# A change to a kernel

A Trainium2 kernel in raw Bass for eight cores. Each change is traced through the code before it is run; then its result is given, and at the end why.

## The inputs

From the reference program:

~~~python
D_MODEL = 1024
BATCH = 8
SEQ = 2048
DEPTH = 4
DEC_BATCH = 128
DEC_SEQ = 8
PAST_LEN = 16384
PAGE_SIZE = 128
E_MIX = 2 * D_MODEL
HEAD_DIM = 128
W_A = 6 * HEAD_DIM
W_B = 4 * HEAD_DIM
W_C = E_MIX - W_A - W_B
N_HEADS_A = W_A // HEAD_DIM
CHUNK = 128
POOL_WINDOWS = (2, 4, 8, 16)
N_POOL_GROUPS = len(POOL_WINDOWS)
POOL_GW = W_B // N_POOL_GROUPS
POOL_BUF = max(POOL_WINDOWS) - 1
CONV_W = 3
CONV_BUF = CONV_W - 1
EPS = 1e-6
IN_WIDTHS = (W_A, W_A, W_A, W_B, W_B, W_C, W_C, W_C, W_C)
IN_TOTAL = sum(IN_WIDTHS)
IN_SPLITS = tuple(int(s) for s in np.cumsum(IN_WIDTHS)[:-1])
kernel_name = "hymba_style_gmlp_pool_shortconv_decode_step"
def setup_inputs(seed: int = 0) -> dict:
    key = jax.random.key(seed)
    ks = jax.random.split(key, 16)
    f = jnp.float32
    nrm = lambda k, s: jax.random.normal(k, s, dtype=f)
    return {
        "x_prompt": nrm(ks[0], (BATCH, SEQ, D_MODEL)),
        "x_sample": nrm(ks[1], (DEC_BATCH, DEC_SEQ, D_MODEL)),
        "state_pool": nrm(ks[2], (DEPTH, DEC_BATCH, POOL_BUF, W_B)),
        "state_conv": nrm(ks[3], (DEPTH, DEC_BATCH, CONV_BUF, W_C)) * 0.5,
        "pre_norm_g": 1.0 + 0.05 * nrm(ks[4], (DEPTH, D_MODEL)),
        "w_in": nrm(ks[5], (DEPTH, D_MODEL, IN_TOTAL)) * D_MODEL ** -0.5,
        "v_norm_g": 1.0 + 0.05 * nrm(ks[6], (DEPTH, W_A)),
        "w_spatial": nrm(ks[7], (DEPTH, N_HEADS_A, CHUNK, CHUNK)) * CHUNK ** -0.5,
        "b_spatial": 1.0 + 0.1 * nrm(ks[8], (DEPTH, N_HEADS_A, CHUNK)),
        "w_pool_group": nrm(ks[9], (DEPTH, N_POOL_GROUPS, POOL_GW, POOL_GW)) * POOL_GW ** -0.5,
        "pool_scale": 1.0 + 0.1 * nrm(ks[10], (DEPTH, W_B)),
        "conv_w": nrm(ks[11], (DEPTH, CONV_W, W_C)) * CONV_W ** -0.5,
        "w_out": nrm(ks[12], (DEPTH, E_MIX, D_MODEL)) * E_MIX ** -0.5,
        "post_norm_g": 1.0 + 0.05 * nrm(ks[13], (DEPTH, D_MODEL)),
    }
~~~

## The kernel

This version passes the check below. Parts that the changes do not touch are left out, as marked.

~~~python
import numpy as np
from contextlib import ExitStack
import concourse.bass as bass
import concourse.mybir as mybir
from concourse.bass_utils import run_bass_kernel_spmd
F32 = mybir.dt.float32
BF16 = mybir.dt.bfloat16
AF = mybir.ActivationFunctionType
ALU = mybir.AluOpType
DEPTH = 4
D = 1024
SEQ = 2048
NCORE = 8
SB = 16
ST = 8
WA, WB, WC = 768, 512, 768
EIN = 6400
EPS = 1e-6
OFF_U, OFF_V, OFF_ZA, OFF_P, OFF_ZB, OFF_XC, OFF_BG, OFF_CG, OFF_ZC = (
    0, 768, 1536, 2304, 2816, 3328, 4096, 4864, 5632)
POOL_W = (2, 4, 8, 16)
GROUPS = [
# ... lines 23 to 26 left out
GT = 6
GTOK = GT * 128
NSLOT = 17
NSCR = 10
NX = 4
NHI = 3
NHO = 2
NT = 17
# ... lines 35 to 37 left out
PH = 16
# ... lines 39 to 46 left out
    icnt = np.zeros((128, 4, PH), np.float32)
# ... lines 48 to 51 left out
def _w_order():
    out = [(("p", gi), OFF_P + gi * 128, 128) for gi in range(4)]
    out += [("v0", OFF_V, 512), ("v1", OFF_V + 512, 256)]
    for h in range(6):
        out += [(("za", h), OFF_ZA + h * 128, 128), (("u", h), OFF_U + h * 128, 128)]
        if h < 4:
            out.append((("zb", h), OFF_ZB + h * 128, 128))
    for c in range(6):
        for n, o in (("zc", OFF_ZC), ("cg", OFF_CG), ("xc", OFF_XC), ("bg", OFF_BG)):
            out.append(((n, c), o + c * 128, 128))
    return out
W_ORDER = _w_order()
W_READ = []
# ... lines 65 to 70 left out
    def __init__(self):
        self.w = None
        self.r = {}
class Q:
    def __init__(self, h, sem, is_pe=False):
        self.h = h
        self.sem = sem
        self.count = 0
        self.waited = {}
        self.is_pe = is_pe
class DSem:
    def __init__(self, sem, shared=False):
        self.sem = sem
        self.count = 0
        if shared:
            SHARED[id(sem)] = self
SHARED = {}
def toks_of(rs):
    out = []
    for r in rs:
        if r.w is not None:
            out.append(r.w)
        out.extend(r.r.values())
    return out
def emit(q, fn, reads=(), writes=(), dsem=None, extra=()):
    deps = {}
    def add(tok):
        if tok is None:
            return
        s, v = tok
        k = id(s)
        if k in SHARED:
            v = SHARED[k].count
        if k not in deps or deps[k][1] < v:
            deps[k] = (s, v)
    for r in reads:
        add(r.w)
    for w in writes:
        add(w.w)
        for tok in w.r.values():
            add(tok)
    for tok in extra:
        add(tok)
    for k, (s, v) in deps.items():
        if q.is_pe and s is q.sem:
            continue
        if q.waited.get(k, 0) >= v:
            continue
        q.h.wait_ge(s, v)
        q.waited[k] = v
    ins = fn(q.h)
    if dsem is not None:
        dsem.count += 16
        ins.then_inc(dsem.sem, 16)
        tok = (dsem.sem, dsem.count)
    else:
        q.count += 1
        ins.then_inc(q.sem, 1)
        tok = (q.sem, q.count)
    for w in writes:
        w.w = tok
        w.r = {}
    for r in reads:
        k = id(tok[0])
        if k not in r.r or r.r[k][1] < tok[1]:
            r.r[k] = tok
    return tok
def build_nc():
    nc = bass.Bass("TRN2", target_bir_lowering=False)
    def din(name, shape):
        return nc.dram_tensor(name, list(shape), F32, kind="ExternalInput").ap()
    def dout(name, shape):
        return nc.dram_tensor(name, list(shape), F32, kind="ExternalOutput").ap()
# ... lines 144 to 160 left out
    icnt_d = din("icnt", [128, 4 * PH])
# ... lines 162 to 166 left out
    nsc_s = dout("nsc_s", [DEPTH, 128, 6 * 32])
    vs_o = dout("vs_o", [DEPTH, 128, WA])
    xd = nc.dram_tensor("xd", [NT, 128, D], F32).ap()
    hd = nc.dram_tensor("hd", [NT, 128, D], BF16).ap()
    with ExitStack() as es:
        E = es.enter_context
        def sb(name, shape, dt):
            return E(nc.sbuf_tensor("sb_" + name, list(shape), dt))
        PE = Q(nc.tensor, E(nc.semaphore("s_pe")), is_pe=True)
        ACT = Q(nc.scalar, E(nc.semaphore("s_act")))
        DVE = Q(nc.vector, E(nc.semaphore("s_dve")))
        POOL = Q(nc.gpsimd, E(nc.semaphore("s_pool")))
        SP = Q(nc.sync, E(nc.semaphore("s_sp")))
        all_dsems = []
        def mk_dsem(name, shared=False):
            d = DSem(E(nc.semaphore(name)), shared)
            all_dsems.append(d)
            return d
        ps = E(nc.psum_tensor("ps", [128, 4096], F32))
        bank_res = [Res() for _ in range(8)]
        cstb = sb("cstb", [128, 128], BF16)
        c32 = sb("c32", [128, C32_N, 128], F32)
        neghalf = sb("neghalf", [128, 1], F32)
        czero = sb("czero", [128, 2], F32)
        wmt = sb("wmt", [128, 6, 128], BF16)
        bdt = sb("bdt", [128, 6, 128], BF16)
        wpg = sb("wpg", [128, DEPTH * 4, 128], BF16)
        pscale = sb("pscale", [128, DEPTH * 4], F32)
        convw = sb("convw", [128, DEPTH * 6 * 3], F32)
        histc = sb("histc", [128, 6, 32], F32)
        scarry = sb("scarry", [128, 6, 32], F32)
        ccarry = sb("ccarry", [128, 6, 2], F32)
        pbs = sb("pbs", [128, 4, 23 * SB], F32)
        pbuf = sb("pbuf", [128, 4, PH + GTOK], F32)
        pw = sb("pw", [128, 2, PH + GTOK], F32)
        icnt = sb("icnt", [128, 4, PH], F32)
        stats = sb("stats", [128, 8], F32)
        pre_bc = sb("pre_bc", [128, D], F32)
        post_bc = sb("post_bc", [128, D], F32)
        vg_bc = sb("vg_bc", [128, WA], F32)
        b_bc = sb("b_bc", [128, 2, 768], F32)
        xs = sb("xs", [128, NX, D], F32)
        hout = sb("hout", [128, NHO, D], BF16)
        hT = sb("hT", [128, 8, GTOK], BF16)
        mix = sb("mix", [128, 16, GTOK], BF16)
        hin = mix[:, 12:16, :].rearrange("p k t -> p (k t)").rearrange("p (s d) -> p s d", s=NHI)
        vn = sb("vn", [128, GT, WA], BF16)
        wout = sb("wout", [128, 16, D], BF16)
        ring = sb("ring", [128, NSLOT * 1024], BF16)
        scr = sb("scr", [128, NSCR, 512], F32)
        R = {n: Res() for n in (
            "c32", "neghalf", "czero", "wmt", "bdt", "wpg", "pscale", "convw", "histc",
            "scarry", "ccarry", "icnt", "pre_bc", "post_bc", "vg_bc", "b_bc", "cid")}
        R_pbs = [Res() for _ in range(4)]
        R_pbuf = [Res() for _ in range(4)]
        R_pw = [Res(), Res()]
        R_xs = [Res() for _ in range(NX)]
        R_hin = [Res() for _ in range(NHI)]
        R_hout = [Res() for _ in range(NHO)]
        R_xd = [Res() for _ in range(NT)]
        R_hd = [Res() for _ in range(NT)]
        R_hT = [Res() for _ in range(GT)]
        R_mix = [[Res() for _ in range(2)] for _ in range(16)]
        R_vn = [Res() for _ in range(GT)]
        R_scr = [Res() for _ in range(NSCR)]
        R_stat = [Res() for _ in range(8)]
        R_wout = [Res() for _ in range(4)]
        d_setup = mk_dsem("d_setup", True)
        d_setup_sw = mk_dsem("d_setup_sw", True)
        d_cid = mk_dsem("d_cid")
        d_xs = [mk_dsem(f"d_xs{j}") for j in range(NX)]
        d_hT = [mk_dsem(f"d_hT{j}") for j in range(GT)]
        d_hout = [mk_dsem(f"d_hout{j}") for j in range(NHO)]
        d_par = {n: mk_dsem("d_" + n) for n in ("pre", "post", "vg", "b", "pbs", "histc")}
        d_pw = [mk_dsem(f"d_pw{j}") for j in range(2)]
        d_vs = mk_dsem("d_vs")
        d_nsp = mk_dsem("d_nsp", True)
        d_nsc = mk_dsem("d_nsc", True)
        d_wout = [mk_dsem(f"d_wout{i}") for i in range(4)]
        d_ring = [mk_dsem(f"d_r{i}") for i in range(16)]
        st_bank = [0]
        def alloc_banks(n=1):
            p = st_bank[0]
            if n == 2 and p % 2 == 1:
                p += 1
            if p + n > 8:
                p = 0
            st_bank[0] = p + n
            return p
        st_scr = [0]
        def alloc_scr(n=1):
            p = st_scr[0]
            if p + n > NSCR:
                p = 0
            st_scr[0] = p + n
            return p
        st_stat = [0]
        def alloc_stat():
            p = st_stat[0]
            st_stat[0] = (p + 1) % 8
            return p
        def bank(b, n=512):
            return ps[:, 512 * b:512 * b + n]
# ... lines 270 to 273 left out
        class WAlloc:
            pass
        def ring_try_alloc():
            if not pending:
                return False
            item = pending[0]
            n = item["slots"]
            pos = ring_state["pos"]
            if pos + n > NSLOT:
                if any(slot_owner[s] is not None for s in range(pos, NSLOT)):
                    return False
                pos = 0
            if any(slot_owner[s] is not None for s in range(pos, pos + n)):
                return False
            pending.pop(0)
            a = item["alloc"]
            a.slots = list(range(pos, pos + n))
            a.res = [slot_res[s] for s in a.slots]
            for s in a.slots:
                slot_owner[s] = a
            ring_state["pos"] = pos + n
            idx = ring_state["n"]
            ring_state["n"] += 1
            ds = d_ring[idx % 16]
            prev_tok = (ds.sem, ds.count) if ds.count > 0 else None
            ncols = item["ncols"]
            view = ring[:, pos * 1024:pos * 1024 + 8 * ncols].rearrange("p (k e) -> p k e", k=8)
            a.ap = view
            src = w_in[item["l"]][:, 8 * item["r0"]:8 * (item["r0"] + ncols)]
            flat = ring[:, pos * 1024:pos * 1024 + 8 * ncols]
            emit(POOL, lambda g: g.dma_start(out=flat, in_=src), writes=a.res, dsem=ds,
                 extra=[prev_tok] if prev_tok else [])
            return True
        def pump():
            while ring_try_alloc():
                pass
        def release(a):
            for s in a.slots:
                slot_owner[s] = None
            pump()
        def need(a):
            guard = 0
            while not hasattr(a, "slots"):
                assert ring_try_alloc(), "weight ring deadlock (increase NSLOT)"
                guard += 1
                assert guard < 100
            return a
        pass_list = [(g, l) for l in range(DEPTH) for g in range(len(GROUPS))]
        wsched = {}
        for (g, l) in pass_list:
            d = {}
            for name, r0, ncols in W_READ:
                a = WAlloc()
                pending.append({"alloc": a, "l": l, "r0": r0, "ncols": ncols, "slots": ncols // 128})
                d[name] = a
            wsched[(g, l)] = d
        def act(out, in_, func, reads, writes, scale=1.0, accum=None):
            kw = {}
            if accum is not None:
                kw["accum_out"] = accum
            return emit(ACT, lambda a: a.activation(out=out, in_=in_, func=func, scale=scale, **kw),
                        reads=reads, writes=writes)
        def dve_tt(out, in0, in1, op, reads, writes):
            return emit(DVE, lambda v: v.tensor_tensor(out=out, in0=in0, in1=in1, op=op),
                        reads=reads, writes=writes)
        def dve_stt(out, in0, scalar, in1, op0, op1, reads, writes):
            return emit(DVE, lambda v: v.scalar_tensor_tensor(out=out, in0=in0, scalar=scalar, in1=in1,
                                                              op0=op0, op1=op1),
                        reads=reads, writes=writes)
        def dve_copy(out, in_, reads, writes):
            return emit(DVE, lambda v: v.tensor_copy(out, in_), reads=reads, writes=writes)
        def rstd_from(si):
            col = stats[:, si:si + 1]
            emit(POOL, lambda g: g.tensor_scalar(out=col, in0=col, scalar1=EPS, scalar2=None, op0=ALU.add),
                 reads=[R_stat[si]], writes=[R_stat[si]])
            emit(POOL, lambda g: g.tensor_tensor(out=col, in0=col, in1=neghalf[:], op=ALU.pow),
                 reads=[R_stat[si], R["neghalf"]], writes=[R_stat[si]])
            return col
        st_rot = {"xs": 0, "hin": 0, "hout": 0}
        def rot(name, n):
            p = st_rot[name]
            st_rot[name] = (p + 1) % n
            return p
        def setup_loads():
            emit(SP, lambda s_: s_.dma_start(out=c32[:].rearrange("p a b -> p (a b)"), in_=cst32_d),
                 writes=[R["c32"]], dsem=d_setup)
            emit(SP, lambda s_: s_.dma_start(out=pscale[:], in_=pscale_d), writes=[R["pscale"]], dsem=d_setup)
            emit(SP, lambda s_: s_.dma_start(out=convw[:], in_=convw_d), writes=[R["convw"]], dsem=d_setup)
            emit(SP, lambda s_: s_.dma_start(out=icnt[:].rearrange("p a b -> p (a b)"), in_=icnt_d),
                 writes=[R["icnt"]], dsem=d_setup)
        def setup_pool():
            emit(POOL, lambda g_: g_.dma_start(out=cstb[:], in_=cstb_d), writes=[R["cid"]], dsem=d_cid)
            emit(POOL, lambda g_: g_.memset(neghalf[:], -0.5), writes=[R["neghalf"]])
            emit(POOL, lambda g_: g_.memset(czero[:], 0.0), writes=[R["czero"]])
            for gi in range(4):
                emit(DVE, lambda v_, gi=gi: v_.memset(pbuf[:, gi, 0:PH], 0.0), writes=[R_pbuf[gi]])
        def warm_up():
            act(stats[:, 0:1], czero[:, 0:1], AF.Square, reads=[R["czero"]], writes=[R_stat[0]])
            emit(DVE, lambda v_: v_.memset(mix[:, 0, 0:512], 0.0), writes=R_mix[0])
            fill_pe(24)
        def fill_pe(k):
            def fill(pe):
                for _ in range(k):
                    ins = pe.matmul(bank(7), lhsT=mix[:, 0, 0:128], rhs=mix[:, 0, 0:512], start=True, stop=True)
                return ins
            emit(PE, fill, reads=R_mix[0], writes=[bank_res[7]])
        def setup_wpg():
            emit(POOL, lambda g_: g_.dma_start(out=wpg[:], in_=w_pg.rearrange("l g d e -> d (l g) e")),
                 writes=[R["wpg"]], dsem=d_setup_sw)
        def stage_spatial(src, i):
            emit(SP, lambda q: q.dma_start(out=pw[:, i, 0:768], in_=src), writes=[R_pw[i]], dsem=d_pw[i])
        def mask_spatial(dst, dname, i, mask):
            dve_tt(dst[:], pw[:, i, 0:768].rearrange("p (a b) -> p a b", a=6),
                   c32[:, mask, :].unsqueeze(1).to_broadcast([128, 6, 128]), ALU.mult,
                   reads=[R_pw[i], R["c32"]], writes=[R[dname]])
        def load_sample_layer(l):
            emit(SP, lambda q: q.dma_start(out=pbs[:, :, 0:15 * SB],
                                           in_=sp_in[l].rearrange("p (g t) -> p g t", g=4)),
                 writes=R_pbs, dsem=d_par["pbs"])
            emit(SP, lambda q: q.dma_start(out=histc[:].rearrange("p c k -> p (c k)"), in_=sc_in[l]),
                 writes=[R["histc"]], dsem=d_par["histc"])
        def load_pre(l, q=SP):
            emit(q, lambda q: q.dma_start(out=pre_bc[:], in_=pre_g[l]), writes=[R["pre_bc"]], dsem=d_par["pre"])
        def load_post(l):
            emit(SP, lambda q: q.dma_start(out=post_bc[:], in_=post_g[l]), writes=[R["post_bc"]], dsem=d_par["post"])
        def load_vg(l):
            emit(SP, lambda q: q.dma_start(out=vg_bc[:], in_=v_g[l]), writes=[R["vg_bc"]], dsem=d_par["vg"])
        def load_b(l):
            emit(SP, lambda q: q.dma_start(out=b_bc[:].rearrange("p a b -> p (a b)"), in_=b_sp[l]),
                 writes=[R["b_bc"]], dsem=d_par["b"])
        def wout_piece(l, k):
            src = w_out[l].rearrange("p (k d) -> p k d", k=16)
            q4 = k // 4
            ex = toks_of([R_wout[q4]]) if k % 4 == 0 else []
            emit(POOL, lambda q: q.dma_start(out=wout[:, k, :], in_=src[:, k, :]), dsem=d_wout[q4], extra=ex)
            if k % 4 == 3:
                R_wout[q4].w = (d_wout[q4].sem, d_wout[q4].count)
                R_wout[q4].r = {}
        def load_x(l, t, q=SP):
            s = rot("xs", NX)
            if l == 0:
                src = x_s if t == 16 else x_p[t * 128:(t + 1) * 128, :]
                rd = []
            else:
                src = xd[t]
                rd = [R_xd[t]]
            emit(q, lambda q_: q_.dma_start(out=xs[:, s, :], in_=src), reads=rd, writes=[R_xs[s]], dsem=d_xs[s])
            return s
        def load_hT(j, t):
            emit(SP, lambda q: q.dma_start_transpose(out=hT[:, :, j * 128:(j + 1) * 128], in_=hd[t]),
                 reads=[R_hd[t]], writes=[R_hT[j]], dsem=d_hT[j])
        def norm_rows(s, dst, R_dst):
            si = alloc_stat()
            ju = alloc_scr()
            act(scr[:, ju, :].bitcast(BF16), xs[:, s, :], AF.Square, reads=[R_xs[s]],
                writes=[R_scr[ju], R_stat[si]], scale=float(D) ** -0.5, accum=stats[:, si:si + 1])
            rs = rstd_from(si)
            dve_stt(dst, xs[:, s, :], rs, pre_bc[:], ALU.mult, ALU.mult,
                    reads=[R_xs[s], R_stat[si], R["pre_bc"]], writes=[R_dst])
        def norm_to_hd(s, t):
            o = rot("hout", NHO)
            norm_rows(s, hout[:, o, :], R_hout[o])
            emit(SP, lambda q: q.dma_start(out=hd[t], in_=hout[:, o, :]), reads=[R_hout[o]], writes=[R_hd[t]],
                 dsem=d_hout[o])
        def t_job(j, s):
            b = alloc_banks()
            pb = bank(b).bitcast(BF16)
            def tr(pe):
                for k in range(8):
                    ins = pe.transpose(out=pb[:, k * 128:(k + 1) * 128], in_=hin[:, s, k * 128:(k + 1) * 128],
                                       identity=cstb[:])
                return ins
            emit(PE, tr, reads=[R_hin[s], R["cid"]], writes=[bank_res[b]])
            act(hT[:, :, j * 128:(j + 1) * 128], pb.rearrange("p (k t) -> p k t", k=8), AF.Copy,
                reads=[bank_res[b]], writes=[R_hT[j]])
        def v_job(g, l, j):
            tiles, sts = GROUPS[g]
            nt = len(tiles)
            t = tiles[j]
            W = wsched[(g, l)]
            is_s = (t == 16)
            b = alloc_banks(2)
            def vjob(pe):
                for (c0, n, bo) in ((0, 512, 0), (512, 256, 1)):
                    for k in range(8):
                        ins = pe.matmul(ps[:, 512 * (b + bo):512 * (b + bo) + n],
                                        lhsT=hT[:, k, j * 128:(j + 1) * 128],
                                        rhs=W[f"v{bo}"].ap[:, k, 0:n], start=(k == 0), stop=(k == 7))
                return ins
            emit(PE, vjob, reads=[R_hT[j]] + W["v0"].res + W["v1"].res, writes=[bank_res[b], bank_res[b + 1]])
            vps = ps[:, 512 * b:512 * b + WA]
            si = alloc_stat()
            ju = alloc_scr()
            act(scr[:, ju, :].bitcast(BF16)[:, 0:WA], vps, AF.Square, reads=[bank_res[b], bank_res[b + 1]],
                writes=[R_scr[ju], R_stat[si]], scale=float(WA) ** -0.5, accum=stats[:, si:si + 1])
            rs = rstd_from(si)
            if is_s:
                sv = alloc_scr(2)
                R_sv = [R_scr[sv], R_scr[sv + 1]]
                stg = scr[:, sv:sv + 2, :].rearrange("p a b -> p (a b)")[:, 0:WA]
            dve_stt(vn[:, j, :], vps, rs, vg_bc[:], ALU.mult, ALU.mult,
                    reads=[bank_res[b], bank_res[b + 1], R_stat[si], R["vg_bc"]], writes=[R_vn[j]])
            if is_s:
                dve_stt(stg, vps, rs, vg_bc[:], ALU.mult, ALU.mult,
                        reads=[bank_res[b], bank_res[b + 1], R_stat[si], R["vg_bc"]], writes=R_sv)
                emit(SP, lambda q: q.dma_start(out=vs_o[l], in_=stg), reads=R_sv, dsem=d_vs)
        def in_job(b, wa, sts_i):
            j0, n, _ = sts_i
            N = n * 128
            def f(pe):
                for k in range(8):
                    ins = pe.matmul(bank(b, N), lhsT=wa.ap[:, k, :], rhs=hT[:, k, j0 * 128:j0 * 128 + N],
                                    start=(k == 0), stop=(k == 7))
                return ins
            emit(PE, f, reads=[R_hT[j0 + jj] for jj in range(n)] + wa.res, writes=[bank_res[b]])
        def np_of(sts_i):
            j0, n, is_s = sts_i
            return (n - 1 if is_s else n) * 128
        def p_job(g, l, gi, si_):
            sti = GROUPS[g][1][si_]
            j0, n, is_s = sti
            b = alloc_banks()
            in_job(b, need(wsched[(g, l)][("p", gi)]), sti)
            Np = np_of(sti)
            act(pbuf[:, gi, PH + j0 * 128:PH + j0 * 128 + Np], bank(b, Np), AF.Copy,
                reads=[bank_res[b]], writes=[R_pbuf[gi]])
            if is_s:
                act(pbs[:, gi, 15 * SB:23 * SB], ps[:, 512 * b + Np:512 * b + Np + 128], AF.Copy,
                    reads=[bank_res[b]], writes=[R_pbs[gi]])
        later = []
        def later_pop(n):
            for _ in range(min(n, len(later))):
                later.pop(0)()
        def window_ops(src, n0, n, step, w, R_src):
            cur, R_cur, off, k = src, R_src, 0, 1
            buf = 0
            while k < w:
                ext = (w - 2 * k) * step
                a = n0 - ext
                ln = n + ext
                o, i0, i1 = (pw[:, buf, 0:ln], cur[:, a - off:a - off + ln],
                             cur[:, a - off - k * step:a - off - k * step + ln])
                later.append(lambda o=o, i0=i0, i1=i1, r_=R_cur, w_=R_pw[buf]:
                             dve_tt(o, i0, i1, ALU.add, reads=[r_], writes=[w_]))
                cur, R_cur, off = pw[:, buf, :], R_pw[buf], a
                buf ^= 1
                k *= 2
            return cur[:, n0 - off:n0 - off + n], R_cur
        def pool_vec(g, l, gi):
            tiles, sts = GROUPS[g]
            w = POOL_W[gi]
            Np = sum(np_of(x) for x in sts)
            dv = mix[:, 6 + gi, :]
            R_d = R_mix[6 + gi]
            src = pbuf[:, gi, :]
            sv, R_s = window_ops(src, PH, Np, 1, w, R_pbuf[gi])
            def tail():
                dve_stt(dv[:, 0:Np], sv, 1.0 / w, src[:, PH:PH + Np], ALU.mult, ALU.subtract,
                        reads=[R_s, R_pbuf[gi]], writes=R_d)
                if tiles[0] == 0:
                    dve_tt(sv[:, 0:PH], sv[:, 0:PH], icnt[:, gi, :], ALU.mult, reads=[R_s, R["icnt"]], writes=[R_s])
                    dve_tt(dv[:, 0:PH], sv[:, 0:PH], src[:, PH:2 * PH], ALU.subtract,
                           reads=[R_s, R_pbuf[gi]], writes=R_d)
                if g < len(GROUPS) - 1:
                    dve_copy(src[:, 0:PH], src[:, Np:Np + PH], reads=[R_pbuf[gi]], writes=[R_pbuf[gi]])
                else:
                    emit(DVE, lambda v_: v_.memset(src[:, 0:PH], 0.0), writes=[R_pbuf[gi]])
            later.append(tail)
            if sts[-1][2]:
                srs = pbs[:, gi, :]
                sv2, R_s2 = window_ops(srs, 15 * SB, 128, SB, w, R_pbs[gi])
                later.append(lambda: dve_stt(dv[:, Np:Np + 128], sv2, 1.0 / w, srs[:, 15 * SB:23 * SB],
                                             ALU.mult, ALU.subtract, reads=[R_s2, R_pbs[gi]], writes=R_d))
        def zb_job(g, l, gi, si_):
            sti = GROUPS[g][1][si_]
            N = sti[1] * 128
            b = alloc_banks()
            in_job(b, need(wsched[(g, l)][("zb", gi)]), sti)
            gz = alloc_scr()
            act(scr[:, gz, 0:N], bank(b, N), AF.Silu, reads=[bank_res[b]], writes=[R_scr[gz]])
            return gz
        def wpg_job(g, l, gi, si_, gz):
            j0, n, _ = GROUPS[g][1][si_]
            N = n * 128
            b = alloc_banks()
            dv = mix[:, 6 + gi, j0 * 128:j0 * 128 + N]
            emit(PE, lambda pe: pe.matmul(bank(b, N), lhsT=wpg[:, l * 4 + gi, :], rhs=dv, start=True, stop=True),
                 reads=[R_mix[6 + gi][si_], R["wpg"]], writes=[bank_res[b]])
            dve_stt(dv, bank(b, N), pscale[:, l * 4 + gi:l * 4 + gi + 1], scr[:, gz, 0:N], ALU.mult, ALU.mult,
                    reads=[bank_res[b], R_scr[gz], R["pscale"]], writes=[R_mix[6 + gi][si_]])
        def pool_state_out(l):
            emit(SP, lambda q: q.dma_start(
                out=nsp_p[l].rearrange("p (a b) -> p a b", a=4), in_=pbuf[:, :, 512:512 + PH]),
                 reads=R_pbuf, dsem=d_nsp)
            emit(SP, lambda q: q.dma_start(out=nsp_s[l].rearrange("p (g t) -> p g t", g=4),
                                           in_=pbs[:, :, 8 * SB:23 * SB]),
                 reads=R_pbs, dsem=d_nsp)
# ... lines 571 to 575 left out
            def ojob(pe):
                for half in range(2):
                    for k in range(16):
                        ins = pe.matmul(bank(b + half), lhsT=mix[:, k, j * 128:(j + 1) * 128],
                                        rhs=wout[:, k, half * 512:(half + 1) * 512],
                                        start=(k == 0), stop=(k == 15))
                return ins
# ... lines 583 to 605 left out
        def conv_state_out(l):
            emit(SP, lambda q: q.dma_start(out=nsc_p[l], in_=ccarry[:].rearrange("p a b -> p (a b)")),
                 reads=[R["ccarry"]], dsem=d_nsc)
            emit(SP, lambda q: q.dma_start(out=nsc_s[l], in_=scarry[:].rearrange("p a b -> p (a b)")),
                 reads=[R["scarry"]], dsem=d_nsc)
        def pool_phase(g, l, order, hook):
            nst = len(GROUPS[g][1])
            done = [0] * 4
            for i, (gi, si_) in enumerate(order):
                p_job(g, l, gi, si_)
                done[gi] += 1
                if done[gi] == nst:
                    release(wsched[(g, l)][("p", gi)])
                    pool_vec(g, l, gi)
                hook(i)
        def v_phase(g, l, hook):
            W = wsched[(g, l)]
            need(W["v0"])
            need(W["v1"])
            for j in range(len(GROUPS[g][0])):
                v_job(g, l, j)
                hook(j)
            release(W["v0"])
            release(W["v1"])
        def a_phase(g, l, hook):
            W = wsched[(g, l)]
            sts = GROUPS[g][1]
            for h in range(6):
                wza = need(W[("za", h)])
                wu = need(W[("u", h)])
                t1s = []
                for si_, sti in enumerate(sts):
                    j0, n, is_s = sti
                    N = n * 128
                    b = alloc_banks()
                    in_job(b, wza, sti)
                    ga = alloc_scr()
                    act(scr[:, ga, 0:N], bank(b, N), AF.Silu, reads=[bank_res[b]], writes=[R_scr[ga]])
                    b = alloc_banks()
                    in_job(b, wu, sti)
                    t1 = alloc_scr()
                    t1s.append(t1)
                    dve_tt(scr[:, t1, 0:N], bank(b, N), scr[:, ga, 0:N], ALU.mult,
                           reads=[bank_res[b], R_scr[ga]], writes=[R_scr[t1]])
                release(wza)
                release(wu)
                for si_, (j0, n, is_s) in enumerate(sts):
                    N = n * 128
                    npr = n - 1 if is_s else n
                    b = alloc_banks()
                    def sjob(pe, b=b, j0=j0, n=n, npr=npr):
                        for jj in range(n):
                            o = ps[:, 512 * b + jj * 128:512 * b + (jj + 1) * 128]
                            rhs = wmt[:, h, :] if jj < npr else bdt[:, h, :]
                            ins = pe.matmul(o, lhsT=vn[:, j0 + jj, h * 128:(h + 1) * 128], rhs=rhs,
                                            start=True, stop=True)
                        return ins
                    emit(PE, sjob, reads=[R_vn[j0 + jj] for jj in range(n)] + [R["wmt"], R["bdt"]],
                         writes=[bank_res[b]])
                    t1 = t1s[si_]
                    sm = alloc_scr()
                    for (c0, m, k) in ((0, npr, 0), (npr, n - npr, 1)):
                        if m == 0:
                            continue
                        bv = b_bc[:, k, h * 128:(h + 1) * 128]
                        o_ = scr[:, sm, c0 * 128:(c0 + m) * 128]
                        i_ = ps[:, 512 * b + c0 * 128:512 * b + (c0 + m) * 128]
                        if m > 1:
                            bv = bv.unsqueeze(1).to_broadcast([128, m, 128])
                            o_ = o_.rearrange("p (n t) -> p n t", n=m)
                            i_ = i_.rearrange("p (n t) -> p n t", n=m)
                        dve_tt(o_, i_, bv, ALU.add, reads=[bank_res[b], R["b_bc"]], writes=[R_scr[sm]])
                    dve_tt(mix[:, h, j0 * 128:j0 * 128 + N], scr[:, sm, 0:N], scr[:, t1, 0:N], ALU.mult,
                           reads=[R_scr[sm], R_scr[t1]], writes=[R_mix[h][si_]])
                later_pop(4 if g == 2 else 2)
                if h < 4:
                    if h == 3:
                        later_pop(len(later))
                    gzs = [zb_job(g, l, h, si_) for si_ in range(len(sts))]
                    release(W[("zb", h)])
                    for si_ in range(len(sts)):
                        wpg_job(g, l, h, si_, gzs[si_])
                hook(h)
        def c_phase(g, l, hook):
            W = wsched[(g, l)]
            sts = GROUPS[g][1]
            for c in range(6):
                wzc = need(W[("zc", c)])
                wcg = need(W[("cg", c)])
                wxc = need(W[("xc", c)])
# ... lines 696 to 698 left out
                for si_, sti in enumerate(sts):
                    j0, n, is_s = sti
                    N = n * 128
                    b = alloc_banks()
                    in_job(b, wzc, sti)
                    gc = alloc_scr()
                    act(scr[:, gc, 0:N], bank(b, N), AF.Silu, reads=[bank_res[b]], writes=[R_scr[gc]])
                    b = alloc_banks()
                    in_job(b, wcg, sti)
                    cgs = alloc_scr()
                    act(scr[:, cgs, 0:N], bank(b, N), AF.Copy, reads=[bank_res[b]], writes=[R_scr[cgs]])
                    b = alloc_banks()
                    in_job(b, wxc, sti)
                    cb_ = si_ % 2
                    cxb = pw[:, cb_, :]
                    R_cx = R_pw[cb_]
                    npr = n - 1 if is_s else n
                    Np = npr * 128
                    y = alloc_scr()
                    segs = []
                    late_c = []
                    if npr > 0:
                        first = g == 0 and si_ == 0
                        act(cxb[:, 0:2], czero[:] if first else ccarry[:, c, :], AF.Copy,
                            reads=[R["czero"] if first else R["ccarry"]], writes=[R_cx])
                        dve_tt(cxb[:, 2:2 + Np], bank(b, Np), scr[:, cgs, 0:Np], ALU.mult,
                               reads=[bank_res[b], R_scr[cgs]], writes=[R_cx])
                        late_c.append(lambda: act(ccarry[:, c, :], cxb[:, Np:Np + 2], AF.Copy,
                                                  reads=[R_cx], writes=[R["ccarry"]]))
                        segs.append(([cxb[:, 0:Np], cxb[:, 1:1 + Np], cxb[:, 2:2 + Np]],
                                     scr[:, y, 0:Np]))
                    if is_s:
                        o_s = (2 + Np) if npr > 0 else 0
                        cx = cxb[:, o_s:o_s + 10 * SB]
                        act(cx[:, 0:2 * SB], histc[:, c, :], AF.Copy, reads=[R["histc"]], writes=[R_cx])
                        dve_tt(cx[:, 2 * SB:10 * SB], ps[:, 512 * b + Np:512 * b + Np + 128],
                               scr[:, cgs, Np:Np + 128], ALU.mult,
                               reads=[bank_res[b], R_scr[cgs]], writes=[R_cx])
                        late_c.append(lambda: act(scarry[:, c, :], cx[:, 8 * SB:10 * SB], AF.Copy,
                                                  reads=[R_cx], writes=[R["scarry"]]))
                        segs.append(([cx[:, 0:8 * SB], cx[:, SB:9 * SB], cx[:, 2 * SB:10 * SB]],
                                     scr[:, y, Np:Np + 128]))
                    for (taps, yv) in segs:
                        emit(ACT, lambda a_, yv=yv, taps=taps: a_.activation(out=yv, in_=taps[0], func=AF.Copy, scale=cw[:, 0:1]),
                             reads=[R_cx, R["convw"]], writes=[R_scr[y]])
                        dve_stt(yv, taps[1], cw[:, 1:2], yv, ALU.mult, ALU.add,
                                reads=[R_cx, R["convw"], R_scr[y]], writes=[R_scr[y]])
                        dve_stt(yv, taps[2], cw[:, 2:3], yv, ALU.mult, ALU.add,
                                reads=[R_cx, R["convw"], R_scr[y]], writes=[R_scr[y]])
                    for f_ in late_c:
                        f_()
                    b = alloc_banks()
                    in_job(b, wbg, sti)
                    dve_tt(scr[:, gc, 0:N], bank(b, N), scr[:, gc, 0:N], ALU.mult,
                           reads=[bank_res[b], R_scr[gc]], writes=[R_scr[gc]])
                    dve_tt(mix[:, 10 + c, j0 * 128:j0 * 128 + N], scr[:, y, 0:N], scr[:, gc, 0:N], ALU.mult,
                           reads=[R_scr[y], R_scr[gc]], writes=[R_mix[10 + c][si_]])
                release(wcg)
                release(wxc)
                release(wzc)
                release(wbg)
                hook(c)
        def run_pass(pi):
            g, l = pass_list[pi]
            tiles, sts = GROUPS[g]
            nt = len(tiles)
            last = pi == len(pass_list) - 1
            nxt = None if last else pass_list[pi + 1]
            ntiles = [] if last else GROUPS[nxt[0]][0]
            gmaj = [(gi, si_) for gi in range(4) for si_ in range(2)]
            xq = []
            if pi == 0:
                sl = [load_x(0, 0)]
                load_pre(0)
                sl += [load_x(0, 1), load_x(0, 2), load_x(0, 3)]
                def after_x(k):
                    n = 16 * (1 + k // NX)
                    POOL.h.wait_ge(d_xs[k % NX].sem, n)
                    POOL.waited[id(d_xs[k % NX].sem)] = n
                def nr(k):
                    norm_rows(sl[k], hin[:, k % NHI, :], R_hin[k % NHI])
                def tj(k, n):
                    t_job(k, k % NHI)
                    if n:
                        fill_pe(n)
                def pj(gi, si_):
                    p_job(g, l, gi, si_)
                warm_up()
                nr(0)
                nr(1)
                sl.append(load_x(0, 4))
                tj(0, 8)
                after_x(2)
                ring_try_alloc()
                nr(2)
                sl.append(load_x(0, 5))
                tj(1, 5)
                after_x(3)
                ring_try_alloc()
                nr(3)
                tj(2, 4)
                setup_loads()
                load_vg(0)
                pj(0, 0)
                after_x(4)
                ring_try_alloc()
                ring_try_alloc()
                nr(4)
                pj(1, 0)
                tj(3, 0)
                pump()
                nr(5)
                pj(2, 0)
                tj(4, 0)
                pj(3, 0)
                tj(5, 0)
                for gi in range(4):
                    pj(gi, 1)
                    release(wsched[(g, l)][("p", gi)])
                    pool_vec(g, l, gi)
                    later_pop(2 if gi else 0)
                setup_wpg()
                w32 = mix[:, 10:12, :].rearrange("p k t -> p (k t)").bitcast(F32)
                R_w32 = R_mix[10] + R_mix[11]
                emit(SP, lambda q: q.dma_start(out=w32, in_=w_sp[0]), writes=R_w32, dsem=d_pw[1])
                load_b(0)
            else:
                def hook(i):
                    if i == 2:
                        while carry_over:
                            carry_over.pop(0)()
                    elif i > 2:
                        later_pop(2 if g == 2 else 1)
                pool_phase(g, l, gmaj, hook)
            wo = list(range(16)) if g == 0 else []
            init_t = list(GROUPS[pi + 1][0]) if pi < 2 else []
            init_s = []
            def init_load():
                if init_t:
                    t = init_t.pop(0)
                    init_s.append((load_x(0, t), t))
            if pi == 1:
                load_pre(0)
            def hook(j):
                if wo and pi > 0:
                    wout_piece(l, wo.pop(0))
                if j >= 3 or nt - j <= 3:
                    init_load()
                later_pop(2 if g == 2 else 1)
                if pi == 0 and j == 4:
                    dve_tt(wmt[:], w32.rearrange("p (a b) -> p a b", a=6),
                           c32[:, C32_MASKP, :].unsqueeze(1).to_broadcast([128, 6, 128]), ALU.mult,
                           reads=R_w32 + [R["c32"]], writes=[R["wmt"]])
            v_phase(g, l, hook)
            if g == 0:
                load_post(l)
            def hook(h):
                if g == 2 and h == 3:
                    pool_state_out(l)
                if wo and (pi > 0 or h >= 2):
                    wout_piece(l, wo.pop(0))
                if init_s:
                    norm_to_hd(*init_s.pop(0))
                    init_load()
            a_phase(g, l, hook)
            def hook(c):
                for _ in range(3 if pi == 0 else 1):
                    if wo:
                        wout_piece(l, wo.pop(0))
                if c == 1 and (g == 0 or pi == 1) and l + 1 < DEPTH:
                    load_pre(l + 1)
                if c == 0 and g == 2 and l + 1 < DEPTH:
                    load_vg(l + 1)
                    load_b(l + 1)
                if c == 0 and g == 1:
                    load_sample_layer(l)
                if c == 4:
                    for k in range(3):
                        xq.append(load_x(l, tiles[k]))
            c_phase(g, l, hook)
            if g == 2:
                conv_state_out(l)
            stage = None
            if g == 1:
                stage_spatial(w_sm[l], 0)
                stage = lambda: mask_spatial(bdt, "bdt", 0, C32_MASKS)
            elif g == 2 and l + 1 < DEPTH:
                stage_spatial(w_sp[l + 1], 1)
                stage = lambda: mask_spatial(wmt, "wmt", 1, C32_MASKP)
# ... lines 888 to 891 left out
            for j in range(nt):
                post = out_job(g, l, j, xq[j])
                while pend_norm:
                    pend_norm.pop(0)()
                post()
                if norm_l:
                    pend_norm.append(lambda s=xq[j], t=tiles[j]: norm_to_hd(s, t))
                if j + 3 < nt:
                    xq.append(load_x(l, tiles[j + 3]))
                if j == 2 and stage is not None:
                    stage()
            carry_over.extend(pend_norm)
        carry_over = []
        setup_pool()
        for pi in range(len(pass_list)):
            run_pass(pi)
        for dsm in all_dsems:
            if dsm.count:
                nc.sync.wait_ge(dsm.sem, dsm.count)
    return nc
_CACHE = {}
# ... lines 913 to 921 left out
    cstb, cst32, icnt = _host_consts()
# ... lines 923 to 954 left out
    res = run_bass_kernel_spmd(nc, in_maps, core_ids=list(range(NCORE)))
    rs = res.results
# ... lines 957 to 973 left out
~~~

## The check

Each version is built for the chip and then run in the instruction-level simulator with its race detector on. The run must end, and the outputs must be finite and agree with the reference within bounds. A version can fail by a data race, a semaphore race, a deadlock, NaN or inf, wrong values, a read of memory that it has not written, or a refusal by the build. The simulator fills memory that was never written with NaN and refuses most reads of bytes that still belong to an earlier tile.

## Change 1, to the kernel above

~~~diff
--- before.py
+++ after.py
@@ -204,6 +204,7 @@
         pre_bc = sb("pre_bc", [128, D], F32)
         post_bc = sb("post_bc", [128, D], F32)
         vg_bc = sb("vg_bc", [128, WA], F32)
+        vstage = sb("vstage", [128, WA], F32)
         b_bc = sb("b_bc", [128, 2, 768], F32)
         xs = sb("xs", [128, NX, D], F32)
         hout = sb("hout", [128, NHO, D], BF16)
@@ -216,7 +217,7 @@
         scr = sb("scr", [128, NSCR, 512], F32)
         R = {n: Res() for n in (
             "c32", "neghalf", "czero", "wmt", "bdt", "wpg", "pscale", "convw", "histc",
-            "scarry", "ccarry", "icnt", "pre_bc", "post_bc", "vg_bc", "b_bc", "cid")}
+            "scarry", "ccarry", "icnt", "vstage", "pre_bc", "post_bc", "vg_bc", "b_bc", "cid")}
         R_pbs = [Res() for _ in range(4)]
         R_pbuf = [Res() for _ in range(4)]
         R_pw = [Res(), Res()]
@@ -233,6 +234,7 @@
         R_wout = [Res() for _ in range(4)]
         d_setup = mk_dsem("d_setup", True)
         d_setup_sw = mk_dsem("d_setup_sw", True)
+        d_icnt = mk_dsem("d_icnt")
         d_cid = mk_dsem("d_cid")
         d_xs = [mk_dsem(f"d_xs{j}") for j in range(NX)]
         d_hT = [mk_dsem(f"d_hT{j}") for j in range(GT)]
@@ -359,8 +361,6 @@
                  writes=[R["c32"]], dsem=d_setup)
             emit(SP, lambda s_: s_.dma_start(out=pscale[:], in_=pscale_d), writes=[R["pscale"]], dsem=d_setup)
             emit(SP, lambda s_: s_.dma_start(out=convw[:], in_=convw_d), writes=[R["convw"]], dsem=d_setup)
-            emit(SP, lambda s_: s_.dma_start(out=icnt[:].rearrange("p a b -> p (a b)"), in_=icnt_d),
-                 writes=[R["icnt"]], dsem=d_setup)
         def setup_pool():
             emit(POOL, lambda g_: g_.dma_start(out=cstb[:], in_=cstb_d), writes=[R["cid"]], dsem=d_cid)
             emit(POOL, lambda g_: g_.memset(neghalf[:], -0.5), writes=[R["neghalf"]])
@@ -468,15 +468,18 @@
                 writes=[R_scr[ju], R_stat[si]], scale=float(WA) ** -0.5, accum=stats[:, si:si + 1])
             rs = rstd_from(si)
             if is_s:
-                sv = alloc_scr(2)
-                R_sv = [R_scr[sv], R_scr[sv + 1]]
-                stg = scr[:, sv:sv + 2, :].rearrange("p a b -> p (a b)")[:, 0:WA]
+                stg = vstage[:]
+                R_sv = [R["vstage"]]
             dve_stt(vn[:, j, :], vps, rs, vg_bc[:], ALU.mult, ALU.mult,
                     reads=[bank_res[b], bank_res[b + 1], R_stat[si], R["vg_bc"]], writes=[R_vn[j]])
             if is_s:
-                dve_stt(stg, vps, rs, vg_bc[:], ALU.mult, ALU.mult,
-                        reads=[bank_res[b], bank_res[b + 1], R_stat[si], R["vg_bc"]], writes=R_sv)
-                emit(SP, lambda q: q.dma_start(out=vs_o[l], in_=stg), reads=R_sv, dsem=d_vs)
+                def f32_out():
+                    emit(ACT, lambda a: a.activation(out=stg, in_=vps, func=AF.Copy, scale=rs),
+                         reads=[bank_res[b], bank_res[b + 1], R_stat[si], R_vn[j]], writes=R_sv)
+                    emit(POOL, lambda q: q.tensor_tensor(out=stg, in0=stg, in1=vg_bc[:], op=ALU.mult),
+                         reads=R_sv + [R["vg_bc"]], writes=R_sv)
+                    emit(SP, lambda q: q.dma_start(out=vs_o[l], in_=stg), reads=R_sv, dsem=d_vs)
+                v_tail.append(f32_out)
         def in_job(b, wa, sts_i):
             j0, n, _ = sts_i
             N = n * 128
@@ -501,6 +504,7 @@
                 act(pbs[:, gi, 15 * SB:23 * SB], ps[:, 512 * b + Np:512 * b + Np + 128], AF.Copy,
                     reads=[bank_res[b]], writes=[R_pbs[gi]])
         later = []
+        v_tail = []
         def later_pop(n):
             for _ in range(min(n, len(later))):
                 later.pop(0)()
@@ -647,6 +651,8 @@
                     t1s.append(t1)
                     dve_tt(scr[:, t1, 0:N], bank(b, N), scr[:, ga, 0:N], ALU.mult,
                            reads=[bank_res[b], R_scr[ga]], writes=[R_scr[t1]])
+                while v_tail:
+                    v_tail.pop(0)()
                 release(wza)
                 release(wu)
                 for si_, (j0, n, is_s) in enumerate(sts):
@@ -677,7 +683,7 @@
                         dve_tt(o_, i_, bv, ALU.add, reads=[bank_res[b], R["b_bc"]], writes=[R_scr[sm]])
                     dve_tt(mix[:, h, j0 * 128:j0 * 128 + N], scr[:, sm, 0:N], scr[:, t1, 0:N], ALU.mult,
                            reads=[R_scr[sm], R_scr[t1]], writes=[R_mix[h][si_]])
-                later_pop(4 if g == 2 else 2)
+                later_pop(2 if h == 0 else 3)
                 if h < 4:
                     if h == 3:
                         later_pop(len(later))
@@ -768,6 +774,9 @@
             gmaj = [(gi, si_) for gi in range(4) for si_ in range(2)]
             xq = []
             if pi == 0:
+                W0 = wsched[(g, l)]
+                emit(SP, lambda s_: s_.dma_start(out=icnt[:].rearrange("p a b -> p (a b)"), in_=icnt_d),
+                     writes=[R["icnt"]], dsem=d_icnt)
                 sl = [load_x(0, 0)]
                 load_pre(0)
                 sl += [load_x(0, 1), load_x(0, 2), load_x(0, 3)]
@@ -783,30 +792,25 @@
                         fill_pe(n)
                 def pj(gi, si_):
                     p_job(g, l, gi, si_)
+                for _ in range(4):
+                    ring_try_alloc()
                 warm_up()
                 nr(0)
                 nr(1)
                 sl.append(load_x(0, 4))
                 tj(0, 8)
-                after_x(2)
-                ring_try_alloc()
                 nr(2)
                 sl.append(load_x(0, 5))
                 tj(1, 5)
-                after_x(3)
-                ring_try_alloc()
                 nr(3)
                 tj(2, 4)
-                setup_loads()
                 load_vg(0)
                 pj(0, 0)
+                nr(4)
                 after_x(4)
-                ring_try_alloc()
-                ring_try_alloc()
-                nr(4)
+                pump()
                 pj(1, 0)
                 tj(3, 0)
-                pump()
                 nr(5)
                 pj(2, 0)
                 tj(4, 0)
@@ -817,7 +821,11 @@
                     release(wsched[(g, l)][("p", gi)])
                     pool_vec(g, l, gi)
                     later_pop(2 if gi else 0)
+                v1 = W0["v1"].res[0].w
+                SP.h.wait_ge(*v1)
+                SP.waited[id(v1[0])] = v1[1]
                 setup_wpg()
+                setup_loads()
                 w32 = mix[:, 10:12, :].rearrange("p k t -> p (k t)").bitcast(F32)
                 R_w32 = R_mix[10] + R_mix[11]
                 emit(SP, lambda q: q.dma_start(out=w32, in_=w_sp[0]), writes=R_w32, dsem=d_pw[1])
@@ -840,7 +848,7 @@
             if pi == 1:
                 load_pre(0)
             def hook(j):
-                if wo and pi > 0:
+                if wo and (pi > 0 or j >= 2):
                     wout_piece(l, wo.pop(0))
                 if j >= 3 or nt - j <= 3:
                     init_load()
@@ -855,14 +863,14 @@
             def hook(h):
                 if g == 2 and h == 3:
                     pool_state_out(l)
-                if wo and (pi > 0 or h >= 2):
+                if wo:
                     wout_piece(l, wo.pop(0))
                 if init_s:
                     norm_to_hd(*init_s.pop(0))
                     init_load()
             a_phase(g, l, hook)
             def hook(c):
-                for _ in range(3 if pi == 0 else 1):
+                for _ in range(2 if pi == 0 else 1):
                     if wo:
                         wout_piece(l, wo.pop(0))
                 if c == 1 and (g == 0 or pi == 1) and l + 1 < DEPTH:
~~~

### Trace

1. The hunks, in order.
- New SBUF tensor `vstage` [128, 768] fp32, 3072 bytes per partition, with its own `R["vstage"]`.
- New unshared DMA semaphore `d_icnt`; the `icnt` load leaves `setup_loads`.
- `v_job`, sample tile: `stg` becomes `vstage`; the second `dve_stt` becomes the closure `f32_out` (ScalarE copy from `vps` scaled by `rs`, GpSimd multiply by `vg_bc`, SP store on `d_vs`), queued on `v_tail`. The `alloc_scr(2)` goes.
- `a_phase`: `v_tail` is drained after the `za`/`u` loop; `later_pop(2 if h == 0 else 3)`.
- Pass 0: `icnt` loaded first, four `ring_try_alloc()` up front, `after_x(2)` and `after_x(3)` removed, `pump()` moved, SP waits on the `v1` load, `setup_loads()` moved behind the pool loop.
- `wout_piece` counts in the three hooks change for pass 0.

2. Does `vstage` fit? Bytes per partition: ring 34816, wout 32768, mix 24576, scr 20480, xs 16384, pbuf 12544, hT 12288, vn 9216, pre_bc and post_bc 8192, pw 6272, b_bc 6144, pbs 5888, wpg 4096, hout 4096, vg_bc 3072, wmt and bdt 3072, histc and scarry 1536, convw 288, cstb 256, icnt 256, pscale 64, ccarry 48, stats 32, neghalf and czero 12. That is 206396 without `c32`. `C32_N` is left out; each unit costs 512 bytes. With two masks the old total is 207420 and the new one 210492. The Trainium skill, "SBUF — State Buffer", gives about 208 KiB usable after the descriptor scratch. The margin is about 2,300 bytes before padding, enough for `C32_N` up to 6. A refusal is possible only through unprinted sizes.

3. Are the new operands legal? ScalarE reads PSUM fp32, takes `rs` as a [128, 1] pointer scale and writes SBUF; the convolution already uses `func=AF.Copy, scale=cw[:, 0:1]`. A 768-column PSUM read over two banks is what the Square activation in `v_job` does. The GpSimd multiply touches `vstage` and `vg_bc`, both SBUF. Nothing here is refused.

4. Which banks does `f32_out` read, and when? `vps = ps[:, 512 * b:512 * b + WA]` covers banks b and b+1 from `alloc_banks(2)`, so b is even and `st_bank` is b+2 afterwards. `GROUPS` is left out. `np_of` and `npr = n - 1 if is_s else n` place the sample tile last in its subtile, and `sts[-1][2]` marks that subtile as the last. So tile 16 is the last `v_job` of group 2. The hook after it (`wout_piece`, `init_load`, `later_pop`) allocates no bank. Then `a_phase` at h = 0 runs two subtiles (`range(2)` in `gmaj`), two banks each: b+2, b+3, b+4, b+5 modulo 8. With b = 6 these are 0, 1, 2, 3; with b = 0 they are 2 to 5. Neither b nor b+1 is rewritten before the drain, so the v product is still there. The next allocations are the two `sjob` banks b+6, b+7, then the `zb_job` takes b. By then the ScalarE read is recorded in `bank_res[b].r`, and `in_job` waits for it through `for tok in w.r.values(): add(tok)`.

5. Can ScalarE and VectorE meet on banks b, b+1? The Trainium skill, "PSUM — Partial Sum Buffer", counts two readers on different engines in one bank as a collision. Both list the banks only under `reads`, which orders nothing between readers. The added `R_vn[j]` in the activation's reads makes ScalarE wait on the token of the `dve_stt` that writes `vn`, the only VectorE reader of those banks. That entry closes it.

6. Is `rs` still valid at the drain? `alloc_stat` is called in `norm_rows` and `v_job` only. Between the last `v_job` and the drain no `norm_rows` runs: `norm_to_hd` sits in `hook(h)`, after the drain, and `init_t` is empty for pi >= 2. A later writer of column si waits on the recorded read of `R_stat[si]`.

7. `vstage` and `vg_bc`. The activation writes all 768 columns first. GpSimd waits on it through `R_sv`, SP waits on the GpSimd token. In layer 1 the activation waits `d_vs` >= 16, then 32 and 48 in layers 2 and 3, before overwriting; one store is in flight at a time. `load_vg(l + 1)` is emitted in `c_phase` at c = 0, after the drain, and waits on the GpSimd read in `R["vg_bc"].r`. The value is v·rs·g in fp32, as before.

8. The new `later_pop` counts. Queue per pool group: 1, 2, 3, 4 window adds plus a tail, so 2, 3, 4, 5 entries, cumulative 2, 5, 9, 14. `wpg_job` for h needs group h finished.
- Group 2 adds 2, 3, 4, 5 sample entries: cumulative 4, 10, 18, 28. Pool hook: nothing at i = 2; i = 3 to 7 pop 2 each. Queued by i = 3 is 10, by i = 5 is 18, so all 10 pops find work. The v hooks pop 2 per tile. With 17 tiles and `GT = 6`, the groups hold 6, 6 and 5, so 10 more: 20. At h = 0, 1, 2 the totals are 22, 25, 28 against needs of 4, 10, 18; h = 3 drains.
- Groups 0 and 1, pi > 0: 5 pops, then 6: 11 before `a_phase`; 13 at h = 0.
- Pass 0: 6 pops, then 6.
Every need is met.

9. Pass 0, late `setup_loads`. The six early pops are group 0's add and tail, group 1's two adds and tail, and one add of group 2. The tails read `icnt`, now loaded at the top with `writes=[R["icnt"]]` on `d_icnt`; VectorE waits for 16. `c32` is first read at v hook j = 4, `pscale` in `wpg_job`, `convw` in `c_phase`, all after the three loads; readers wait the shared count 48, the full total.

10. Pass 0, the ring. The building of `W_READ` is left out; by `W_ORDER` the four early allocations are p0 to p3, slots 0 to 3. `pj(0, 0)` finds its weights. `pump()` then takes v0 (4 to 7), v1 (8, 9) and seven singles (10 to 16), so `W0["v1"].res` exists. Its token is `d_ring[5]` at 16. That is 13 DMAs on distinct semaphores; reuse from index 16 carries `prev_tok`. The removed `after_x(2)`, `after_x(3)` only paced GpSimd, which never reads `xs`. Can `after_x(4)` hang? It waits `d_xs[0]` >= 32; that load waits on `nr(0)`, whose GpSimd ops precede it, and `nr(4)` is emitted before it. SP's `v1` wait depends on GpSimd passing `after_x(4)` and `rstd_from`, which need only SP DMAs issued earlier. No cycle forms.

11. `wout_piece` in pass 0: j = 2 to 5 gives 4, h = 0 to 5 gives 6, c = 0, 1, 2 give 2 each: 16. For g = 0, pi > 0 it stays 6 + 6 + 4. The reads in `out_job` are left out; all four tokens are set before it.

12. Weighing. No printed line gives a race, a stale read or a cycle. The remaining risk is SBUF space, which hangs on the unprinted `C32_N` and padding. The riskiest new access is the deferred ScalarE read of banks b, b+1: only four banks are allocated before `while v_tail:`, and `R_vn[j]` in its reads orders it behind VectorE. The version is expected to pass.

Verdict before the run: it passes the check (chance of passing: 77 in 100).

### Result

The version passed the check. It also gave the right result on a Trainium2 chip.

## Why change 1 passed

A near version failed with a data race:

~~~text
PsumBankConflict: PSUM bank conflict (core 0): DVE READ(ps) and the earlier Activation READ(ps) both use PSUM bank 6, partitions 0-31, and nothing orders them: the earlier instruction is Activation instruction #254 and engine DVE is only synchronized with Activation instructions through #253.
Prior Instruction I-4998 : ACT Activation out=[dt.float32@sb_scr_set+2048:[[5120, 128], [1, 768]]] in=[dt.float32@ps_set+3072:[[4096, 128], [1, 768]], 0, dt.float32@sb_stats_set+1:[[8, 128], [1, 1]], 0] func=ActivationFunctionType.Copy  update:S[s_act]++1
[cut]
~~~

From that version to this one (the hunks that bear on the fault; 3 others are left out):

~~~diff
--- before.py
+++ after.py
@@ -468,15 +469,16 @@
             rs = rstd_from(si)
             if is_s:
-                sv = alloc_scr(2)
-                R_sv = [R_scr[sv], R_scr[sv + 1]]
-                stg = scr[:, sv:sv + 2, :].rearrange("p a b -> p (a b)")[:, 0:WA]
+                stg = vstage[:]
+                R_sv = [R["vstage"]]
             dve_stt(vn[:, j, :], vps, rs, vg_bc[:], ALU.mult, ALU.mult,
                     reads=[bank_res[b], bank_res[b + 1], R_stat[si], R["vg_bc"]], writes=[R_vn[j]])
             if is_s:
-                emit(ACT, lambda a: a.activation(out=stg, in_=vps, func=AF.Copy, scale=rs),
-                     reads=[bank_res[b], bank_res[b + 1], R_stat[si]], writes=R_sv)
-                emit(POOL, lambda q: q.tensor_tensor(out=stg, in0=stg, in1=vg_bc[:], op=ALU.mult),
-                     reads=R_sv + [R["vg_bc"]], writes=R_sv)
-                emit(SP, lambda q: q.dma_start(out=vs_o[l], in_=stg), reads=R_sv, dsem=d_vs)
+                def f32_out():
+                    emit(ACT, lambda a: a.activation(out=stg, in_=vps, func=AF.Copy, scale=rs),
+                         reads=[bank_res[b], bank_res[b + 1], R_stat[si], R_vn[j]], writes=R_sv)
+                    emit(POOL, lambda q: q.tensor_tensor(out=stg, in0=stg, in1=vg_bc[:], op=ALU.mult),
+                         reads=R_sv + [R["vg_bc"]], writes=R_sv)
+                    emit(SP, lambda q: q.dma_start(out=vs_o[l], in_=stg), reads=R_sv, dsem=d_vs)
+                v_tail.append(f32_out)
         def in_job(b, wa, sts_i):
             j0, n, _ = sts_i
@@ -649,4 +652,6 @@
                     dve_tt(scr[:, t1, 0:N], bank(b, N), scr[:, ga, 0:N], ALU.mult,
                            reads=[bank_res[b], R_scr[ga]], writes=[R_scr[t1]])
+                while v_tail:
+                    v_tail.pop(0)()
                 release(wza)
                 release(wu)
~~~

The riskiest place is the ScalarE copy in `f32_out`, which reads `vps`, the two banks that the `dve_stt` writing `vn[:, j, :]` also reads. By the code, `emit` makes a reader wait only on `r.w`, so the entry `bank_res[b]` leaves two readers of it unordered. The Trainium skill, "PSUM — Partial Sum Buffer", counts ScalarE and VectorE on one bank and quadrant as a collision, reads included; the message agrees.

The near version listed `reads=[bank_res[b], bank_res[b + 1], R_stat[si]]`. Its I-4998 is that copy: `func=ActivationFunctionType.Copy`, 768 columns from `ps_set+3072`, which is 512 × 6, bank 6. VectorE was synchronized only through Activation #253, likely the Square behind `rs`; the copy was #254. The VectorE reader is not named, likely the `vn` `dve_stt`. In the kernel before the change both later readers were VectorE instructions, ordered behind the Square through `R_stat[si]`.

Adding `R_vn[j]` to the reads makes ScalarE wait for that `dve_stt`. The deferral needs the banks kept: four single banks, b+2 to b+5 modulo 8, are allocated before `while v_tail:`, so b and b+1 still hold the product. `R_vn[j]` alone and the deferral alone: not run.

The trace in hindsight. The forecast was right. Step 5 decided it: it named `R_vn[j]` as the entry that orders the two readers, the entry the near version lacked. Step 4's bank count covered the deferral. One clause is false: step 10's "need only SP DMAs issued earlier" leaves out GpSimd's own earlier DMAs, since the Square of `nr(4)` sits in ScalarE's queue behind the copies of the transposes (`cstb`) and of `pj(0, 0)` (p0); these are issued before `after_x(4)`, so its conclusion that no cycle forms stands. The sums 206396 and 210492 and the pop totals 22, 25, 28 recount.

Resting on left-out lines: step 2 (`C32_N`), steps 4 and 8 (`GROUPS`), step 10 (`W_READ`), step 11 (`out_job`), and step 6's "in `norm_rows` and `v_job` only", which cannot cover the unprinted part of `out_job`; `out_job` does not run between the last `v_job` and the drain. Step 3 argued legality from existing code. The result settles SBUF space and operand legality.

To carry over. When a PSUM read moves to another engine under a tracker that orders readers only behind writers, check that it and the other engine's reader of the same bank are ordered, whichever comes first. When the read is deferred, count the bank allocations up to the point where it is emitted.
